# A change to a kernel

A Trainium2 kernel in raw Bass. Each change is traced through the code before it is run; then its result is given, and at the end why.

## The inputs

From the reference program:

~~~python
D_MODEL = 1024
BATCH = 1
SEQ = 256
DEPTH = 2
N_MIXERS = 2
HEAD_DIM = 128
GDN_HEADS = D_MODEL // HEAD_DIM
GDN_CONV = 4
GDN_CHUNK = 64
NSA_Q_HEADS = D_MODEL // HEAD_DIM
NSA_KV_HEADS = NSA_Q_HEADS // 4
CMP_LEN = 32
CMP_STRIDE = 16
SLC_BLOCK = 64
SLC_TOPK = 16
WINDOW = 512
NSA_Q_BLOCK = 64
MEM_TOKENS = 256
MEM_HEADS = 4
NUM_BUCKETS = 32
MAX_DISTANCE = 128
D_FF = ((8 * D_MODEL // 3 + 255) // 256) * 256
FFN_CONV = 3
MEM_WIDTH = MEM_HEADS * HEAD_DIM
MIX_WIDTH = D_MODEL + MEM_WIDTH
GDN_COLS = 4 * GDN_HEADS * HEAD_DIM + 2 * GDN_HEADS
NSA_KV_WIDTH = NSA_KV_HEADS * HEAD_DIM
NSA_COLS = NSA_Q_HEADS * HEAD_DIM + 6 * NSA_KV_WIDTH + 3 * NSA_Q_HEADS
N_GDN = (DEPTH + 1) // 2
N_NSA = DEPTH // 2
EPS = 1e-6
GRID_W = 64
CTX_LEN = 256
HEAD_DIM_2 = 64
ATTN_WIDTH = D_MODEL // 2
N_Q_HEADS = ATTN_WIDTH // HEAD_DIM_2
N_KV_HEADS = 2
Q_GROUP = N_Q_HEADS // N_KV_HEADS
KV_WIDTH = N_KV_HEADS * HEAD_DIM_2
ATTN_SCALE = HEAD_DIM_2 ** -0.5
Q_BLOCK = 128
N_MOD = 9
def setup_inputs(seed=0):
    out = dict(first_inputs(seed))
    for name, value in second_inputs(seed + 1).items():
        if name != "x":
            out[name + "_2"] = value
    return out
def setup_inputs(seed=0):
    import zlib
    import numpy as np
    out = dict(_drawn_inputs(seed))
    spreads = {}
    factors = {'norm_mix_w': 3.047,
     'norm_ffn_w': 2.767,
     'mem_norm_w': 8.0,
     'gdn_norm_w': 4.857,
     'nsa_cmp_pos_k': 8.0,
     'nsa_cmp_pos_v': 10.825,
     'ffn_conv_b': 4.04,
     'ctx_2': 5.216,
     'b_mod_2': 3.765,
     'qk_norm_g_2': 8.0,
     'pool_scale_2': 5.241,
     'v_norm_g_2': 5.536,
     'b_sp_2': 5.444,
     'rel_bias': 2.908}
    for name, (base, spread) in spreads.items():
        noise = np.random.default_rng([zlib.crc32(name.encode()), seed]).standard_normal(out[name].shape)
        drawn = base * np.exp(spread * noise) if base else spread * noise
        out[name] = __import__('jax').numpy.asarray(drawn.astype(out[name].dtype))
    for name, factor in factors.items():
        out[name] = (out[name] * factor).astype(out[name].dtype)
    return out
~~~

## The kernel

This version passes the check below. Parts that the changes do not touch are left out, as marked.

~~~python
import math
import numpy as np
import concourse.bass as bass
from concourse import mybir
F32 = mybir.dt.float32
F32R = mybir.dt.float32r
BF16 = mybir.dt.bfloat16
ALU = mybir.AluOpType
ACT = mybir.ActivationFunctionType
AX_X = mybir.AxisListType.X
P = 128
S = 256
D = 1024
DK = D // P
TT2 = S // P
NH = 8
C = 64
F = 2816
FB = F // P
MEMH = 4
NCMP = (S - 32) // 16 + 1
NMOD = 9 * DK
EPS = 1e-6
SCALE = P ** -0.5
NEG = -1e30
RAW = 3
PAIRS = 2
R = 6
MODS = 4
TILES = 16
BUCKETS = 32
def columns(parts):
    at, out = 0, {}
    for name, width in parts:
        out[name] = (at, at + width)
        at += width
    return out, at
VEC, NVEC = columns([
# ... lines 39 to 42 left out
SMALL, NSMALL = columns([
    ("w_ba", DK * 16), ("w_gate", DK * 24), ("w2_k", P), ("w2_v", P), ("pool_w", 4 * P)])
CST, NCST = columns([
# ... lines 46 to 48 left out
STREAM = [("mem_kv0", 4), ("gdn_in", 18), ("out0", 6), ("ffn0", 33),
# ... lines 50 to 52 left out
NSLOT = sum(n for _, n in STREAM)
class Queue:
    def __init__(self, engine, sem, apart=None):
        self.engine, self.sem, self.n, self.i = engine, sem, 0, None
        self.seen, self.apart = {}, apart
    def wait(self, *ticks):
        for sem, value in ticks:
            if isinstance(value, int):
                if self.seen.get(sem.name, 0) >= value:
                    continue
                self.seen[sem.name] = value
            self.engine.wait_ge(sem, value)
    def done(self, instruction):
        instruction.then_inc(self.sem, 1)
        if self.i is None:
            self.n += 1
            return (self.sem, self.n)
        self.k += 1
        return (self.sem, self.i * self.per + (self.n + self.k))
    def run(self, op, *args, after=(), **kw):
        self.wait(*after)
        if self.apart is not None and self.i is not None:
            self.engine.sem_inc(self.apart, 1)
        return self.done(op(*args, **kw))
    def last(self):
        return (self.sem, self.n)
    def enter(self, i, per):
        self.i, self.per, self.k = i, per, 0
    def leave(self, times):
        assert self.k == self.per
        self.n += times * self.per
        self.i = None
class Ring:
    def __init__(self, raw, high, low, arrived, rounded, split, used):
        self.raw, self.high, self.low = raw, high, low
        self.arrived, self.rounded, self.split_, self.used = arrived, rounded, split, used
        self.g = 0
    def slot(self, i, u):
        at = self.g + u
        high, low = (x[:, at % PAIRS, :].rearrange("p (t c) -> p t c", c=P) for x in (self.high, self.low))
        return (high, low), (self.split_, i * R + (at + 1)), (self.used, i * R + (at + 1))
    def split(self, V, A, i, u):
        at = self.g + u
        A.wait((self.arrived[at % RAW], i * (16 * (R // RAW)) + 16 * (at // RAW + 1)))
        if not isinstance(i, int) or at >= PAIRS:
            A.wait((self.used, i * R + (at - PAIRS + 1)))
        n = TILES * P // 2
        for half in range(2):
            cols = slice(half * n, (half + 1) * n)
            A.engine.activation(self.high[:, at % PAIRS, cols], self.raw[:, at % RAW, cols], ACT.Copy
                                ).then_inc(self.rounded, 1)
            V.wait((self.rounded, i * (2 * R) + (2 * at + 1 + half)))
            last = V.engine.tensor_tensor(self.low[:, at % PAIRS, cols], self.raw[:, at % RAW, cols],
                                          self.high[:, at % PAIRS, cols].bitcast(F32), ALU.subtract)
        last.then_inc(self.split_, 1)
def program(nc, src, weights, y_out, scratch):
    def sbuf(name, shape, dt=F32):
        return nc.alloc_sbuf_tensor(name, [P] + shape, dt)
    V = Queue(nc.vector, nc.alloc_semaphore("vector_done"))
    A = Queue(nc.scalar, nc.alloc_semaphore("scalar_done"), apart=nc.alloc_semaphore("apart"))
    T = Queue(nc.tensor, nc.alloc_semaphore("tensor_done"))
    ring = Ring(sbuf("raw", [RAW, TILES * P]), sbuf("high", [PAIRS, TILES * P], F32R),
                sbuf("low", [PAIRS, TILES * P], F32R), [nc.alloc_semaphore(f"arrived{r}") for r in range(RAW)],
                nc.alloc_semaphore("halves_rounded"), nc.alloc_semaphore("slots_split"),
                nc.alloc_semaphore("slots_used"))
    ve, ac, te = nc.vector, nc.scalar, nc.tensor
    X = sbuf("X", [DK, S])
    SIDE = sbuf("SIDE", [DK, S])
    at_proj = nc.sbuf_base
    PROJ = sbuf("PROJ", [36, S])
    MIX = sbuf("MIX", [12, S])
    KV = sbuf("KV", [DK, S])
    at_areas = nc.sbuf_base
    AR = [sbuf(f"AR{n}", [2048]) for n in range(5)]
    STATE = sbuf("STATE", [NH, P])
    VNEW = sbuf("VNEW", [NH, P])
# ... lines 129 to 134 left out
    RINV = sbuf("RINV", [S])
    RINV2 = sbuf("RINV2", [S])
    zeros = sbuf("zeros", [512], BF16)
    epsc = sbuf("epsc", [4])
    mods = sbuf("mods", [2 * NMOD])
    modc = sbuf("modc", [5 * DK])
    gainA = sbuf("gainA", [DK])
    gainB = sbuf("gainB", [DK])
    tiny = sbuf("tiny", [512])
    XH, XL = (nc.alloc_sbuf_tensor_at(name, [P, 12, S], F32R, offset=at_areas + n * 12 * S * 4)
              for n, name in enumerate(("XH", "XL")))
    HIDH, HIDL = (nc.alloc_sbuf_tensor_at(name, [P, 4, S], F32R, offset=at_proj + n * 4 * S * 4)
                  for n, name in enumerate(("HIDH", "HIDL")))
    BH, BL = (nc.alloc_sbuf_tensor_at(name, [P, 2, 960], F32R, offset=at_areas + n * 2 * 1024 * 4)
              for n, name in enumerate(("BH", "BL")))
    MRING = nc.alloc_sbuf_tensor_at("MRING", [P, MODS, D], F32, offset=at_proj + 8 * S * 4)
    ACC = nc.alloc_psum_tensor("ACC", [P, 4, 512], F32)
    WRK = nc.alloc_psum_tensor("WRK", [P, 4, 512], F32)
    def v_(name, k=0, n=None):
        a, b = VEC[name]
        return vec[:, a + k:(a + k + n if n else b)]
    def s_(name):
        return small[:, SMALL[name][0]:SMALL[name][1]]
    def c_(name):
        return cst[:, CST[name][0]:CST[name][1]]
    ident, ones = c_("ident"), c_("ones")
    def heads(ap, h=NH):
        return ap.rearrange("p (h i) -> p h i", h=h)
    def over_rows(ap, h=NH):
        return ap.unsqueeze(1).broadcast_to([ap.shape[0], h, ap.shape[1]])
    def over_cols(ap, n=P):
        return ap.unsqueeze(2).broadcast_to([ap.shape[0], ap.shape[1], n])
    def flat(ps, a, b):
        return ps[:, a:b, :].rearrange("p b c -> p (b c)")
    def everything():
        return [V.last(), A.last(), T.last(), (ring.used, ring.g)]
    loaded = {}
    def load(name, dst, source):
        loaded[name] = (nc.alloc_semaphore("load_" + name), 16)
        nc.sync.dma_start(dst, source).then_inc(loaded[name][0], 16)
    load("side", SIDE[:, :, :], src["mem"])
    load("vec", vec[:, :], src["vec"])
    load("cst", cst[:, :], src["cst"])
    def fill(n):
        nc.sync.dma_start(ring.raw[:, n % RAW, :], weights[n % NSLOT, :, :]).then_inc(ring.arrived[n % RAW], 16)
    for n in range(RAW):
        fill(n)
# ... lines 182 to 187 left out
    def stream_from(n0, n1):
        full = (n1 - n0) // R
        with nc.sync.Fori(0, full) as i:
            for u in range(R):
                nc.sync.wait_ge(ring.split_, i * R + (n0 + u - RAW + 1))
                nc.sync.dma_start(ring.raw[:, (n0 + u) % RAW, :],
                                  weights[bass.ds(i * R + (n0 + u), 1), :, :].rearrange("a p n -> p (a n)")
                                  ).then_inc(ring.arrived[(n0 + u) % RAW], 16)
        for n in range(n0 + full * R, n1):
            nc.sync.wait_ge(ring.split_, n - RAW + 1)
            fill(n)
    V.run(ve.memset, zeros[:, :], 0.0)
# ... lines 200 to 203 left out
    made = V.last()
    for q in (V, A, T):
        q.wait(made, loaded["vec"], loaded["cst"])
    def mm(out, lhsT, rhs, start=True, stop=True, **kw):
        return te.matmul(out, lhsT, rhs, start=start, stop=stop, **kw)
    def mm3(out, parts, tile, xh, xl, start, stop, **kw):
        high, low = parts
        mm(out, high[:, tile, :], xh, start, False, **kw)
        mm(out, high[:, tile, :], xl, False, False, **kw)
        return mm(out, low[:, tile, :], xh, False, stop, **kw)
    def next_split(i, u):
        at = ring.g + u + PAIRS
        if not isinstance(i, int) or at <= NSLOT:
            ring.split(V, A, i, u + PAIRS)
    def root_table():
        A.run(ac.activation, epsc[:, 2:3], epsc[:, 3:4], ACT.Sqrt)
    def rms_norm(dst, source, gain, after, shift=None, parts=True, blocks=None):
        sq = AR[4][:, :].rearrange("p (k t) -> p k t", t=S)
        sums = WRK[:, 3, 0:S]
        T.wait(*after)
        A.wait(*after)
        for k in range(DK):
            t = A.run(ac.activation, sq[:, k, :], source[:, k, :], ACT.Square, after=[blocks[k]] if blocks else ())
            T.wait(t)
            last = mm(sums, ones, sq[:, k, :], k == 0, k == DK - 1)
        t = A.run(ac.activation, RINV[:, :], sums, ACT.Sqrt, scale=1.0 / D, bias=epsc[:, 0:1], after=[T.done(last)])
        V.wait(*after)
        t = V.run(ve.reciprocal, RINV[:, :], RINV[:, :], after=[t])
        ready = []
        def low_part(k, t):
            ready.append(V.run(ve.scalar_tensor_tensor, XL[:, k, :], dst[:, k, :],
                               0.0 if shift is None else shift[:, k:k + 1], XH[:, k, :].bitcast(F32),
                               ALU.add, ALU.subtract, after=[t]))
        for k in range(DK):
            t = V.run(ve.scalar_tensor_tensor, dst[:, k, :], source[:, k, :], gain[:, k:k + 1], RINV[:, :],
                      ALU.mult, ALU.mult, after=[t] if k == 0 else ())
            if not parts:
                ready.append(t)
                continue
            if k:
                low_part(k - 1, high)
            if shift is None:
                high = A.run(ac.activation, XH[:, k, :], dst[:, k, :], ACT.Copy, after=[t])
            else:
                high = A.run(ac.activation, XH[:, k, :], dst[:, k, :], ACT.Identity, bias=shift[:, k:k + 1], after=[t])
        if parts:
            low_part(DK - 1, high)
        return ready
    def head_norm(blocks, half, divisor, factor, after):
        n = 4 * len(blocks)
        sq = [AR[p // 2][:, (p % 2) * 1024:(p % 2 + 1) * 1024].rearrange("p (k t) -> p k t", t=S) for p in range(4)]
        sel = AR[3][0:16, :].rearrange("p (h c) -> p h c", c=C if half else P)
        made = V.run(ve.tensor_copy, sel[:, 0:16, :], over_cols(ident[0:16, 0:16], C if half else P), after=after)
        sums = WRK[0:16, 3, 0:S]
# ... lines 258 to 278 left out
    def steps(n, body, per):
# ... lines 280 to 290 left out
        ring.g += n
    def project(n, evacuate, reader, per, ready=(), banks=()):
        base, c = reader.n, per[reader]
        def body(i, u):
# ... lines 295 to 298 left out
            else:
                T.wait((reader.sem, i * (R * c) + (base + c * (u - 2))))
            T.wait(made)
            for b in range(2):
                for k in range(DK):
                    if u == 0 and b == 0:
                        T.wait(*ready[k:k + 1])
                    last = mm3(WRK[:, bank, b * S:(b + 1) * S], parts, b * DK + k, XH[:, k, :], XL[:, k, :],
                               k == 0, k == DK - 1)
            last.then_inc(used[0], 1)
            evacuate(i, u, WRK[:, bank, :].rearrange("p (b t) -> p b t", b=2), used)
        steps(n, body, per)
        return [(reader.sem, max(base + c * max(m + 1, 0), 0)) for m in range(n - 3, n)] if n % 3 == 0 else None
    def to_proj(dst, off=0):
        def evacuate(i, u, bank, ready):
            next_split(i, u)
            A.run(ac.activation, dst[:, bass.ds(i * (2 * R) + (2 * u + off), 2), :], bank, ACT.Copy, after=[ready])
        return evacuate
    def open_sums(after):
        T.wait(*after)
        for b in range(4):
            mm(ACC[:, b, :], zeros[:, 0:P], zeros[:, :], skip_group_check=True)
    def add_down(parts, source):
        for kk in range(2):
            for m in range(DK):
                last = mm3(ACC[:, m // 2, (m % 2) * S:(m % 2 + 1) * S], parts, kk * DK + m, *source(kk),
                           False, True, skip_group_check=True)
        return last
    def last_down(parts, source, used):
        ticks = []
        for m in range(DK):
            for kk in range(2):
                last = mm3(ACC[:, m // 2, (m % 2) * S:(m % 2 + 1) * S], parts, kk * DK + m, *source(kk),
                           False, True, skip_group_check=True)
            if m % 2 and m < DK - 1:
                ticks.append(T.done(last))
        last.then_inc(used[0], 1)
        return ticks + [used]
    def out_projection(n, after):
        open_sums(after)
        V.wait(*after)
        A.wait(*after)
        for k in range(n):
            two = slice(2 * k, 2 * k + 2)
            t = A.run(ac.activation, XH[:, two, :], MIX[:, two, :], ACT.Copy)
            V.run(ve.tensor_tensor, XL[:, two, :], MIX[:, two, :], XH[:, two, :].bitcast(F32), ALU.subtract, after=[t])
        first = V.n - n
        root_table()
        for u in range(n):
            parts, made, used = ring.slot(0, u)
            T.wait(made, (V.sem, first + u + 1))
            source = lambda kk: (XH[:, 2 * u + kk, :], XL[:, 2 * u + kk, :])
            if u < n - 1:
                add_down(parts, source).then_inc(used[0], 1)
            else:
                ticks = last_down(parts, source, used)
            next_split(0, u)
        ring.g += n
        return ticks
    def add_sums(dst, ready, gate=None):
        for m in range(DK):
            V.wait(ready[m // 2])
            s = ACC[:, m // 2, (m % 2) * S:(m % 2 + 1) * S]
            if gate is None:
                V.run(ve.tensor_tensor, dst[:, m, :], s, dst[:, m, :], ALU.add)
            else:
                V.run(ve.scalar_tensor_tensor, dst[:, m, :], s, gate[:, m:m + 1], dst[:, m, :], ALU.mult, ALU.add)
        return [(V.sem, V.n - DK + 1 + m) for m in range(DK)]
    def feed_forward(conv, after, vectors=()):
        hid = AR[3][:, 0:4 * S].rearrange("p (j t) -> p j t", t=S)
        open_sums(after)
        V.wait(*after)
        A.wait(*after)
        ca, cv = (3, 4) if conv is not None else (2, 2)
        base_v, base_u = V.n, ring.g
        trips = (FB - 2) // 4
        if vectors:
            modulation_loads(vectors, trips, after)
        def up(i, j, u):
            parts, made, used = ring.slot(i, u)
            bank = WRK[:, j % 4, :]
            if not isinstance(i, int) or j >= 4:
                T.wait((V.sem, i * (4 * cv) + (base_v + cv * (j - 3))))
            T.wait(made)
            for b in range(2):
                for k in range(DK):
                    last = mm3(bank[:, b * S:(b + 1) * S], parts, b * DK + k, XH[:, k, :], XL[:, k, :],
                               k == 0, k == DK - 1)
            last.then_inc(used[0], 1)
            next_split(i, u)
            gate, val, out = bank[:, 0:S], bank[:, S:2 * S], hid[:, j % 4, :]
            if conv is None:
                t = A.run(ac.activation, out, gate, ACT.Silu, after=[used])
            else:
                def col(tap):
                    at = VEC["ffn_conv"][0] + (conv * 3 + tap) * FB if tap < 3 else VEC["ffn_bias"][0] + conv * FB
                    return vec[:, bass.ds(i * 4 + (at + j), 1)]
                t = A.run(ac.activation, out, gate, ACT.Identity, scale=col(2), bias=col(3), after=[used])
                t = V.run(ve.scalar_tensor_tensor, out[:, 1:S], gate[:, 0:S - 1], col(1), out[:, 1:S],
                          ALU.mult, ALU.add, after=[t])
                t = V.run(ve.scalar_tensor_tensor, out[:, 2:S], gate[:, 0:S - 2], col(0), out[:, 2:S],
                          ALU.mult, ALU.add, after=[t])
                t = A.run(ac.activation, out, out, ACT.Silu, after=[t])
            t = V.run(ve.tensor_tensor, out, out, val, ALU.mult, after=[t])
            if not isinstance(i, int) or j >= 4:
                A.wait((ring.used, i * R + (base_u + 3 * ((j - 4) // 2) + 5)))
            t = A.run(ac.activation, HIDH[:, j % 4, :], out, ACT.Copy, after=[t])
            V.run(ve.tensor_tensor, HIDL[:, j % 4, :], out, HIDH[:, j % 4, :].bitcast(F32), ALU.subtract, after=[t])
        def down(i, p, u):
            parts, made, used = ring.slot(i, u)
            T.wait(made, (V.sem, i * (4 * cv) + (base_v + cv * (2 * p + 2))))
            add_down(parts, lambda kk: (HIDH[:, (2 * p + kk) % 4, :], HIDL[:, (2 * p + kk) % 4, :])
                     ).then_inc(used[0], 1)
            next_split(i, u)
        up(0, 0, 0)
        up(0, 1, 1)
        ring.g += 2
        with nc.Fori(0, trips) as i:
            V.enter(i, 4 * cv)
            A.enter(i, 4 * ca)
            for half in range(2):
                for j in range(2):
                    up(i, 2 + 2 * half + j, 3 * half + j)
                    if vectors:
                        modulation_products(vectors, i, 2 * half + j)
                down(i, half, 3 * half + 2)
            V.leave(trips)
            A.leave(trips)
        ring.g += trips * R
        if vectors:
            modulation_rest(vectors, trips)
        down(0, FB // 2 - 1, 0)
        ring.g += 1
        return [(ring.used, ring.g)] * 4
    mod_used = nc.alloc_semaphore("mod_blocks_used")
    mod_arrived = [nc.alloc_semaphore(f"mod_arrived{r}") for r in range(MODS)]
    taken = [0]
    COND = {"c": VNEW[:, :, :].rearrange("p h d -> p (h d)"), "c_ctx": STATE[:, :, :].rearrange("p h d -> p (h d)")}
    def modulation_loads(vectors, trips, after):
        each, first, rest = vectors[0:3]
        n, g = each * trips + rest, taken[0]
        G = Queue(nc.gpsimd, None)
        G.wait(*after)
        def fetch(i, u):
            if not isinstance(i, int) or g + u >= MODS:
                nc.gpsimd.wait_ge(mod_used, i * MODS + (g + u - MODS + 1))
            nc.gpsimd.dma_start(MRING[:, (g + u) % MODS, :],
                                src["wmod"][bass.ds(i * MODS + (first + u), 1), :, :].rearrange("a p k -> p (a k)")
                                ).then_inc(mod_arrived[(g + u) % MODS], 16)
# ... lines 448 to 452 left out
        assert n % MODS == 0
    def modulation_block(vectors, i, per_trip, u):
        what, dst = vectors[3:5]
        g = taken[0] + u
        V.wait((mod_arrived[g % MODS], i * (16 * per_trip // MODS) + 16 * (g // MODS + 1)))
        at = vectors[1] + u
        ve.scalar_tensor_tensor(MRING[:, g % MODS, :], MRING[:, g % MODS, :], 1.0, COND[what], ALU.mult, ALU.mult,
                                accum_out=dst[:, bass.ds(i * per_trip + at, 1)]).then_inc(mod_used, 1)
    def modulation_products(vectors, i, quarter):
        each = vectors[0]
        assert each % MODS == 0
        for b in range(each // 4):
            modulation_block(vectors, i, each, quarter * (each // 4) + b)
    def modulation_rest(vectors, trips):
        each, _, rest = vectors[0:3]
        for u in range(rest):
            modulation_block(vectors, 0, 0, each * trips + u)
        taken[0] += each * trips + rest
    def attend(units):
        copied, weighted = [], []
        for n in range(len(units) + 2):
            if n >= 2:
                T.wait(copied[n - 2])
                if units[n - 2]["values"]:
                    units[n - 2]["values"]()
            if n < len(units):
                scored = units[n]["scores"]()
            if 1 <= n <= len(units):
                u = units[n - 1]
                prob, space = u["prob"], u["space"]
                count, nk = prob.shape[1:3]
                tot = u["stats"][:, count:2 * count]
                t = V.run(ve.reciprocal, tot, tot, after=[weighted[n - 1]])
                if u["gate"] is not None:
                    t = V.run(ve.tensor_tensor, tot, tot, u["gate"], ALU.mult, after=[t])
                t = V.run(ve.tensor_tensor, prob, prob, over_cols(tot, nk), ALU.mult, after=[t])
                T.wait(t)
                kts = nk // P
                for h in range(count):
                    for kt in range(kts):
                        at = h * kts + kt
                        last = te.transpose(space[:, at // 4, (at % 4) * P:(at % 4 + 1) * P],
                                            prob[:, h, kt * P:(kt + 1) * P], ident)
                copied.append(A.run(ac.activation, u["turned"],
                                    flat(space, 0, count * kts // 4).rearrange("p (h k q) -> p h k q", h=count, k=kts),
                                    ACT.Copy, after=[T.done(last)]))
            if n < len(units):
                u = units[n]
                view, prob = u["view"], u["prob"]
                count = view.shape[1]
                mx, tot = u["stats"][:, 0:count], u["stats"][:, count:2 * count]
                t = V.run(ve.tensor_reduce, mx, view, AX_X, ALU.max, after=[scored])
                t = V.run(ve.tensor_scalar, mx, mx, -u["scale"], None, ALU.mult, after=[t])
                for h in range(count):
                    t = A.run(ac.activation, prob[:, h, :], view[:, h, :], ACT.Exp, bias=mx[:, h:h + 1],
                              scale=u["scale"], accum_out=tot[:, h:h + 1], after=[t])
                weighted.append(t)
    def memory_units(qm):
        vtok = MIX[:, 8:12, :].rearrange("p b t -> p (b t)").rearrange("p (m h d) -> p m h d", m=TT2, h=MEMH)
        PT = AR[1][:, :].rearrange("p (h m q) -> p h m q", h=MEMH, m=TT2)
        def unit(a):
            space = WRK[:, 2 * a:2 * a + 2, :]
            def scores():
                for h in range(MEMH):
                    last = mm(space[:, h // 2, (h % 2) * S:(h % 2 + 1) * S], qm[:, h, a * P:(a + 1) * P], KV[:, h, :])
                return T.done(last)
            def values():
                T.wait(V.last())
                for h in range(MEMH):
                    for m in range(TT2):
                        last = mm(ACC[:, h // 2, (h % 2) * S:(h % 2 + 1) * S], vtok[:, m, h, :], PT[:, h, m, :],
                                  m == 0, m == TT2 - 1)
                A.run(ac.activation, MIX[:, 8:12, :], flat(ACC, 0, 2).rearrange("p (h q) -> p h q", h=MEMH), ACT.Copy,
                      after=[T.done(last)])
            return dict(scores=scores, space=space, view=flat(space, 0, 2).rearrange("p (h k) -> p h k", h=MEMH),
                        prob=heads(AR[0][:, a * 1024:(a + 1) * 1024], MEMH), stats=tiny[:, 288 + 16 * a:304 + 16 * a],
                        scale=SCALE, gate=None, turned=PT[:, :, :, a * P:(a + 1) * P], values=values if a else None)
        return [unit(a) for a in range(TT2)]
    def memory_keys(layer):
        mem_n = AR[3][:, :].rearrange("p (k t) -> p k t", t=S)
        t = rms_norm(mem_n, SIDE, v_("mem_norm", layer * DK, DK), [loaded["side"]] + everything())
        project(4, to_proj(KV), A, {A: 1}, ready=t)
        T.wait(A.last())
        for m in range(TT2):
            for h in range(MEMH):
                last = te.transpose(ACC[:, m, h * P:(h + 1) * P], KV[:, MEMH + h, m * P:(m + 1) * P], ident)
        A.run(ac.activation, MIX[:, 8:12, :].rearrange("p b t -> p (b t)"), flat(ACC, 0, 2), ACT.Copy, after=[T.done(last)])
    def gated_delta_mixer():
        H = AR[3][:, :].rearrange("p (k t) -> p k t", t=S)
# ... lines 542 to 546 left out
            def tap(b, j):
                return vec[:, bass.ds(block + (b + VEC["gdn_conv"][0] + j * 3 * NH), 1)]
            def out(b, j=3):
                return PROJ[:, bass.ds(block + b, 1), 3 - j:S].rearrange("p a t -> p (a t)")
# ... lines 551 to 569 left out
        ev = everything()
        qk = [PROJ[:, 4 * n:4 * n + 4, :] for n in range(4)]
        ev = [head_norm(qk, False, 1, lambda n, piece, spread: V.run(
            ve.scalar_tensor_tensor, piece, spread, SCALE if n < 2 else 1.0, piece, ALU.mult, ALU.mult), ev)]
# ... lines 574 to 599 left out
        V.run(ve.tensor_tensor, bg, bg, beta, ALU.mult, after=[ta])
        t = V.run(ve.tensor_tensor, kg, gtot, gc, ALU.subtract)
        small_done = A.run(ac.activation, kg, kg, ACT.Exp, after=[t])
        EA, EG, LT = AR[1], AR[2], AR[3]
        fre = everything()
        eg_done = []
        for a in range(TT2):
            work = heads(AR[0][:, a * 1024:(a + 1) * 1024])
            E = heads(EA[:, a * 1024:(a + 1) * 1024])
            G = heads(EG[:, a * 1024:(a + 1) * 1024])
            L = heads(LT[:, a * 1024:(a + 1) * 1024])
# ... lines 611 to 634 left out
        AT = EA
        gl = tiny[:, 160:192].rearrange("p (n h) -> p n h", n=4)
        for a in range(TT2):
            G = heads(EG[:, a * 1024:(a + 1) * 1024])
# ... lines 639 to 681 left out
        KB, KD, VB = AR[3], AR[2], AR[0]
        U = PROJ[:, 16:24, :].rearrange("p b t -> p (b t)")
        WT = PROJ[:, 8:16, :].rearrange("p b t -> p (b t)")
        done = V.last()
# ... lines 686 to 714 left out
        ready = [V.last(), A.last()]
# ... lines 716 to 745 left out
        ev = everything()
# ... lines 747 to 750 left out
        V.run(ve.tensor_tensor, o, o, z, ALU.mult, after=[t, tz])
    def sparse_mixer():
        H = AR[3][:, :].rearrange("p (k t) -> p k t", t=S)
        t = rms_norm(H, X, v_("norm_mix", DK, DK), everything())
        T.wait(*t, loaded["tab"], loaded["onehot"])
        last = mm(WRK[0:NH, 3, :], tab[0:BUCKETS + 1, :], onehot[0:BUCKETS + 1, :])
        line = AR[4][0:NH, 0:512]
        t = A.run(ac.activation, line, WRK[0:NH, 3, :], ACT.Copy, after=[T.done(last)])
        put, got = nc.alloc_semaphore("bias_line_stored"), nc.alloc_semaphore("bias_table_loaded")
# ... lines 760 to 776 left out
        ev = everything()
# ... lines 778 to 794 left out
        for n in range(2):
            for s in range(2):
                u = 2 * n + s
                parts, made, used = ring.slot(0, u)
                T.wait(made, (V.sem, V.n - 1 + n))
                for l in range(16):
                    at = slice((s * 16 + l) * 30, (s * 16 + l) * 30 + 30)
# ... lines 802 to 804 left out
                    last = mm(WRK[0:30, n, 0:P], BH[:, n, at], low[:, l, :], False, s == 1 and l == 15)
                last.then_inc(used[0], 1)
                next_split(0, u)
            hid_t = small_[0:30, 384 + n * P:384 + (n + 1) * P]
            T.wait(A.run(ac.activation, hid_t, WRK[0:30, n, 0:P], ACT.Silu, after=[used]))
            t = T.done(te.transpose(WRK[:, 2 + n, 0:30], hid_t, ident[0:30, 0:30]))
            A.run(ac.activation, hidden[n], WRK[:, 2 + n, 0:30], ACT.Copy, after=[t])
# ... lines 812 to 828 left out
        PCT = MIX[:, 0:8, :]
# ... lines 830 to 871 left out
            def scores():
                y0 = P * (1 - a)
                for b in range(2):
                    mm(sc[:, 2 * b:2 * b + 2, :], flip, table[:, g * 4 + 2 * b:g * 4 + 2 * b + 2, y0:y0 + nk],
                       skip_group_check=True)
                for h in range(4):
                    last = mm(sc[:, h, :], q[:, g * 4 + h, a * P:(a + 1) * P], kvp[:, kblock, 0:nk], False, True,
                              skip_group_check=True)
                return T.done(last)
            def values():
                for h in range(4):
                    mm(out[:, g * 4 + h, :], vtok[:, 0, j, :], PTs[:, h, 0, :], False, True, skip_group_check=True)
                    last = mm(out[:, g * 4 + h, P:S], vtok[:, 1, j, :], PTs[:, h, 1, P:S], False, True,
                              skip_group_check=True)
                if j >= 2:
                    V.run(ve.tensor_copy, MIX[:, 4 * g:4 * g + 4, :], out[:, 4 * g:4 * g + 4, :], after=[T.done(last)])
# ... lines 888 to 890 left out
        attend([unit(j, a) for j in range(4) for a in range(TT2)] + memory_units(qm))
    def modulation_of(layer, part, which):
        if which == "c_ctx":
            return modc[:, part * DK:(part + 1) * DK]
        return mods[:, layer * NMOD + part * DK:layer * NMOD + (part + 1) * DK]
    def add_bias(dst, first, n):
        V.run(ve.tensor_tensor, dst, dst, v_("b_mod", first, n), ALU.add, after=[(mod_used, taken[0])])
    def modulated(source, layer, n, which, blocks):
        dst = AR[3][:, :].rearrange("p (k t) -> p k t", t=S)
        ev = everything()
        V.run(ve.scalar_tensor_tensor, gainA[:, :], modulation_of(layer, 3 * n + 1, which), 1.0,
              v_("norm_g", (layer * 3 + n) * DK, DK), ALU.add, ALU.mult, after=ev)
        return rms_norm(dst, source, gainA, ev if blocks is None else ev[1:], modulation_of(layer, 3 * n, which), blocks=blocks)
    def half_ffn(stream, layer, n, which, blocks=None, vectors=()):
        modulated(stream, layer, n, which, blocks)
        gate = tiny[:, 320:328]
        V.run(ve.tensor_scalar, gate, modulation_of(layer, 3 * n + 2, which), 0.5, None, ALU.mult)
        ready = feed_forward(None, everything(), vectors)
        return add_sums(stream, ready, gate)
    def attention_and_pool(blocks):
        KK = PROJ[:, 4:8, :].rearrange("p b t -> p (b t)").rearrange("p (g t) -> p g t", g=2)
        VT = PROJ[:, 8:10, :].rearrange("p b t -> p (b t)")
        pool = PROJ[:, 10:14, :]
        T.wait(*modulated(SIDE, 0, 1, "c_ctx", None))
        def keys_values(w):
            def evacuate(i, u, bank, ready):
                next_split(i, u)
                block = 2 * u
# ... lines 919 to 931 left out
        project(2, keys_values(0), A, {A: 1})
        T.wait(*modulated(X, 0, 1, "c", None), A.last())
        base = A.n
        for u in range(6):
            parts, made, used = ring.slot(0, u)
            if u >= 3:
                T.wait((A.sem, base + (1, 3, 4)[u - 3]))
            T.wait(made)
            for b in range(2):
                if u == 5 and b == 1:
                    continue
                for k in range(DK):
                    last = mm3(WRK[:, u % 3, b * S:(b + 1) * S], parts, b * DK + k, XH[:, k, :], XL[:, k, :],
                               k == 0, k == DK - 1)
            last.then_inc(used[0], 1)
            keys_values(1)(0, u, WRK[:, u % 3, :].rearrange("p (b t) -> p b t", b=2), used)
        ring.g += 6
        ev = everything()
        sq = AR[0]
        ev = [head_norm([PROJ[:, 0:4, :], PROJ[:, 4:8, :]], True, C, lambda n, piece, spread: V.run(
            ve.scalar_tensor_tensor, piece, spread, v_("qk_norm", n, 1), piece, ALU.mult, ALU.mult), ev)]
        T.wait(*ev)
        for b in range(4):
            mm(WRK[:, b // 2, (b % 2) * S:(b % 2 + 1) * S], c_("rope"), PROJ[:, b, :])
# ... lines 956 to 961 left out
        for dst, part in ((PROJ[:, 0:4, :], turn[:, 0:4, :]), (KK[:, :, S:2 * S], turn[:, 4:6, :])):
# ... lines 963 to 965 left out
        ev = everything()
        T.wait(*ev)
        for kt in range(4):
            last = te.transpose(WRK[:, 3, kt * P:(kt + 1) * P], VT[:, kt * P:(kt + 1) * P], ident)
# ... lines 970 to 975 left out
            def scores():
                for h in range(4):
                    part = slice(((g * 4 + h) % 2) * C, ((g * 4 + h) % 2 + 1) * C)
                    last = mm(space[:, h, :], PROJ[part, (g * 4 + h) // 2, a * P:(a + 1) * P], KK[part, g, :])
                return T.done(last)
            def values():
                for h in range(4):
                    part = slice(((g * 4 + h) % 2) * C, ((g * 4 + h) % 2 + 1) * C)
                    for kt in range(4):
                        last = mm(WRK[part, h // 2, 0:S], vtok[:, kt, g * C:(g + 1) * C], PTs[:, h, kt, :],
                                  kt == 0, kt == 3)
                T.wait(A.run(ac.activation, MIX[:, 2 * g:2 * g + 2, :], WRK[:, 0:2, 0:S], ACT.Copy, after=[T.done(last)]))
# ... lines 988 to 991 left out
        ev = everything()
# ... lines 993 to 995 left out
        V.run(ve.memset, pa, 0.0, after=ev)
# ... lines 997 to 1015 left out
    def gmlp(blocks):
        T.wait(*modulated(X, 1, 1, "c", blocks))
        def gelu(i, u, bank, ready):
            next_split(i, u)
            A.run(ac.activation, PROJ[:, bass.ds(i * (2 * R) + 2 * u, 2), :], bank, ACT.Gelu_apprx_tanh, after=[ready])
        project(8, gelu, A, {A: 1})
        u, v = PROJ[:, 0:8, :], PROJ[:, 8:16, :]
        VN = AR[3][:, :].rearrange("p (k t) -> p k t", t=S)
# ... lines 1024 to 1045 left out
    H = AR[3][:, :].rearrange("p (k t) -> p k t", t=S)
    G = nc.gpsimd
    memory_keys(0)
    gated_delta_mixer()
    G.wait_ge(V.sem, V.n)
    G.wait_ge(T.sem, T.n)
    for name in ("c", "c_ctx"):
        loaded[name] = (nc.alloc_semaphore("load_" + name), 16)
        G.dma_start(COND[name], src[name].partition_broadcast(P)).then_inc(loaded[name][0], 16)
    T.wait(*everything())
    A.wait(*everything())
    attend(memory_units(PROJ[:, 32:36, :]))
    blocks = add_sums(X, out_projection(6, everything()))
    t = rms_norm(H, X, v_("norm_ffn", 0, DK), everything()[1:], blocks=blocks)
    for name in ("c", "c_ctx"):
        t = A.run(ac.activation, COND[name], COND[name], ACT.Silu, after=[loaded[name]])
    blocks = add_sums(X, feed_forward(0, everything(), (8, 0, 0, "c_ctx", modc)))
    memory_keys(1)
    sparse_mixer()
    load_side = nc.alloc_semaphore("in_context")
    nc.scalar.wait_ge(V.sem, V.n)
    nc.scalar.wait_ge(T.sem, T.n)
    nc.scalar.dma_start(SIDE[:, :, :], src["ctx"]).then_inc(load_side, 16)
    loaded["w_sp"] = (nc.alloc_semaphore("load_w_sp"), 16)
    nc.scalar.wait_ge(A.sem, A.n)
    nc.scalar.dma_start(KV[:, 0:4, :], src["w_sp"].rearrange("p (k t) -> p k t", t=S)).then_inc(loaded["w_sp"][0], 16)
    blocks = add_sums(X, out_projection(6, everything()))
    rms_norm(H, X, v_("norm_ffn", DK, DK), everything()[1:], blocks=blocks)
    blocks = add_sums(X, feed_forward(1, everything(), (8, 0, 0, "c", mods)))
    rms_norm(H, X, v_("final_norm"), everything(), parts=False)
    V.run(ve.tensor_copy, X[:, :, :], H, after=[V.last()])
    add_bias(modc[:, :], 0, 5 * DK)
    add_bias(mods[:, 0:5 * DK], 0, 5 * DK)
    V.wait(V.last())
    for q_ in (V, A):
        q_.wait((load_side, 16))
    half_ffn(SIDE, 0, 0, "c_ctx", vectors=(8, 40, 0, "c", mods))
    half_ffn(X, 0, 0, "c", vectors=(8, 80, 0, "c", mods))
    add_bias(mods[:, 5 * DK:15 * DK], 5 * DK, 10 * DK)
    V.wait(V.last())
    blocks = attention_and_pool(None)
    blocks = half_ffn(X, 0, 2, "c", blocks, vectors=(4, 120, 4, "c", mods))
    add_bias(mods[:, 15 * DK:18 * DK], 15 * DK, 3 * DK)
    G.wait_ge(mod_used, taken[0])
    loaded["bsp"] = (nc.alloc_semaphore("load_bsp"), 16)
    G.dma_start(VNEW[0:1, :, :].rearrange("p h d -> p (h d)"), src["bsp"].unsqueeze(0)).then_inc(loaded["bsp"][0], 16)
    V.wait(V.last())
    blocks = half_ffn(X, 1, 0, "c", blocks)
    blocks = gmlp(blocks)
    half_ffn(X, 1, 2, "c", blocks)
    assert ring.g == NSLOT
    stored = nc.alloc_semaphore("out_stored")
    nc.sync.wait_ge(V.sem, V.n)
    nc.sync.dma_start(y_out, X[:, :, :]).then_inc(stored, 16)
    nc.sync.wait_ge(stored, 16)
# ... lines 1101 to 1123 left out
    half = 32
# ... lines 1125 to 1147 left out
def fm(x):
    x = np.asarray(x)
    return x.reshape(-1, P).T
def in_slots(w):
    n = w.shape[1] // 256
    return w.reshape(DK, P, n, 2, P).transpose(2, 1, 3, 0, 4).reshape(n, P, TILES * P)
def up_slots(w):
    return w.reshape(DK, P, 2, FB, P).transpose(3, 1, 2, 0, 4).reshape(FB, P, TILES * P)
def down_slots(w):
    return w.reshape(-1, 2, P, D).transpose(0, 2, 1, 3).reshape(-1, P, TILES * P)
def ffn_slots(up, down):
    u, d = up_slots(up), down_slots(down)
    order = [u[0:2]]
    for p in range(1, FB // 2):
        order += [u[2 * p:2 * p + 2], d[p - 1:p]]
    return np.concatenate(order + [d[FB // 2 - 1:]])
def kernel(**inputs):
# ... lines 1165 to 1174 left out
    parts = {
        "mem_kv0": in_slots(g["mem_w_kv"][0]),
        "gdn_in": in_slots(np.concatenate([gdn[:, :4096], gdn[:, 4112:]], axis=1)),
        "out0": down_slots(g["w_out"][0]),
        "ffn0": ffn_slots(g["ffn_w_up"][0], g["ffn_w_down"][0]),
        "mem_kv1": in_slots(g["mem_w_kv"][1]),
# ... lines 1181 to 1188 left out
    parts.update(ffn2c=ff[0, 0], ffn2=ff[0, 0], ffn3=ff[0, 1], ffn4=ff[1, 0], ffn5=ff[1, 1])
# ... lines 1190 to 1216 left out
    aps = {k: nc.dram_tensor("in_" + k, a.shape, F32, kind="ExternalInput").ap() for k, a in arrays.items()}
    y = nc.dram_tensor("y", (P, DK, S), F32, kind="ExternalOutput").ap()
    scratch = nc.dram_tensor("bias_line", (NH, 512), F32, kind="Internal").ap()
# ... lines 1220 to 1223 left out
~~~

## The check

Each version is built for the chip and then run in the instruction-level simulator with its race detector on. The run must end, and the outputs must be finite and agree with the reference within bounds. A version can fail by a data race, a semaphore race, a deadlock, NaN or inf, wrong values, a read of memory that it has not written, or a refusal by the build. The simulator fills memory that was never written with NaN and refuses most reads of bytes that still belong to an earlier tile.

## Change 1, to the kernel above

~~~diff
--- before.py
+++ after.py
@@ -91,20 +91,22 @@
         at = self.g + u
         high, low = (x[:, at % PAIRS, :].rearrange("p (t c) -> p t c", c=P) for x in (self.high, self.low))
         return (high, low), (self.split_, i * R + (at + 1)), (self.used, i * R + (at + 1))
-    def split(self, V, A, i, u):
+    def split(self, V, A, i, u, halves=(0, 1)):
         at = self.g + u
-        A.wait((self.arrived[at % RAW], i * (16 * (R // RAW)) + 16 * (at // RAW + 1)))
-        if not isinstance(i, int) or at >= PAIRS:
-            A.wait((self.used, i * R + (at - PAIRS + 1)))
+        if 0 in halves:
+            A.wait((self.arrived[at % RAW], i * (16 * (R // RAW)) + 16 * (at // RAW + 1)))
+            if not isinstance(i, int) or at >= PAIRS:
+                A.wait((self.used, i * R + (at - PAIRS + 1)))
         n = TILES * P // 2
-        for half in range(2):
+        for half in halves:
             cols = slice(half * n, (half + 1) * n)
             A.engine.activation(self.high[:, at % PAIRS, cols], self.raw[:, at % RAW, cols], ACT.Copy
                                 ).then_inc(self.rounded, 1)
             V.wait((self.rounded, i * (2 * R) + (2 * at + 1 + half)))
             last = V.engine.tensor_tensor(self.low[:, at % PAIRS, cols], self.raw[:, at % RAW, cols],
                                           self.high[:, at % PAIRS, cols].bitcast(F32), ALU.subtract)
-        last.then_inc(self.split_, 1)
+        if 1 in halves:
+            last.then_inc(self.split_, 1)
 def program(nc, src, weights, y_out, scratch):
     def sbuf(name, shape, dt=F32):
         return nc.alloc_sbuf_tensor(name, [P] + shape, dt)
@@ -215,27 +217,44 @@
         at = ring.g + u + PAIRS
         if not isinstance(i, int) or at <= NSLOT:
             ring.split(V, A, i, u + PAIRS)
+    owed = []
+    def later_split():
+        if ring.g + PAIRS - 1 <= NSLOT:
+            owed.extend([0, 1])
+    def owed_split(n):
+        for half in owed[:n]:
+            ring.split(V, A, 0, PAIRS - 1, (half,))
+        del owed[:n]
     def root_table():
         A.run(ac.activation, epsc[:, 2:3], epsc[:, 3:4], ACT.Sqrt)
-    def rms_norm(dst, source, gain, after, shift=None, parts=True, blocks=None):
+    def root_mean_square(dst, source, after, blocks=None):
         sq = AR[4][:, :].rearrange("p (k t) -> p k t", t=S)
         sums = WRK[:, 3, 0:S]
+        A.wait(*after)
+        V.wait(*after)
         T.wait(*after)
-        A.wait(*after)
         for k in range(DK):
             t = A.run(ac.activation, sq[:, k, :], source[:, k, :], ACT.Square, after=[blocks[k]] if blocks else ())
-            T.wait(t)
-            last = mm(sums, ones, sq[:, k, :], k == 0, k == DK - 1)
-        t = A.run(ac.activation, RINV[:, :], sums, ACT.Sqrt, scale=1.0 / D, bias=epsc[:, 0:1], after=[T.done(last)])
-        V.wait(*after)
-        t = V.run(ve.reciprocal, RINV[:, :], RINV[:, :], after=[t])
+            if k % 2:
+                T.wait(V.run(ve.tensor_tensor, sq[:, k, :], sq[:, k - 1, :], sq[:, k, :], ALU.add, after=[t]))
+                last = mm(sums, ones, sq[:, k, :], k == 1, k == DK - 1)
+        t = T.done(last)
+        owed_split(1)
+        t = A.run(ac.activation, dst, sums, ACT.Sqrt, scale=1.0 / D, bias=epsc[:, 0:1], after=[t])
+        return V.run(ve.reciprocal, dst, dst, after=[t])
+    def rms_norm(dst, source, gain, after, shift=None, parts=True, blocks=None):
+        t = root_mean_square(RINV[:, :], source, after, blocks)
+        ready = normed(dst, source, gain, RINV, t, shift, parts)
+        owed_split(1)
+        return ready
+    def normed(dst, source, gain, rinv, t, shift=None, parts=True):
         ready = []
         def low_part(k, t):
             ready.append(V.run(ve.scalar_tensor_tensor, XL[:, k, :], dst[:, k, :],
                                0.0 if shift is None else shift[:, k:k + 1], XH[:, k, :].bitcast(F32),
                                ALU.add, ALU.subtract, after=[t]))
         for k in range(DK):
-            t = V.run(ve.scalar_tensor_tensor, dst[:, k, :], source[:, k, :], gain[:, k:k + 1], RINV[:, :],
+            t = V.run(ve.scalar_tensor_tensor, dst[:, k, :], source[:, k, :], gain[:, k:k + 1], rinv[:, :],
                       ALU.mult, ALU.mult, after=[t] if k == 0 else ())
             if not parts:
                 ready.append(t)
@@ -350,10 +369,10 @@
             source = lambda kk: (XH[:, 2 * u + kk, :], XL[:, 2 * u + kk, :])
             if u < n - 1:
                 add_down(parts, source).then_inc(used[0], 1)
-            else:
-                ticks = last_down(parts, source, used)
-            next_split(0, u)
+                next_split(0, u)
         ring.g += n
+        ticks = last_down(parts, source, used)
+        later_split()
         return ticks
     def add_sums(dst, ready, gate=None):
         for m in range(DK):
@@ -364,9 +383,8 @@
             else:
                 V.run(ve.scalar_tensor_tensor, dst[:, m, :], s, gate[:, m:m + 1], dst[:, m, :], ALU.mult, ALU.add)
         return [(V.sem, V.n - DK + 1 + m) for m in range(DK)]
-    def feed_forward(conv, after, vectors=()):
+    def feed_forward(conv, after, vectors=(), ready=(), beside=None):
         hid = AR[3][:, 0:4 * S].rearrange("p (j t) -> p j t", t=S)
-        open_sums(after)
         V.wait(*after)
         A.wait(*after)
         ca, cv = (3, 4) if conv is not None else (2, 2)
@@ -382,6 +400,8 @@
             T.wait(made)
             for b in range(2):
                 for k in range(DK):
+                    if isinstance(i, int) and j == 0 and b == 0:
+                        T.wait(*ready[k:k + 1])
                     last = mm3(bank[:, b * S:(b + 1) * S], parts, b * DK + k, XH[:, k, :], XL[:, k, :],
                                k == 0, k == DK - 1)
             last.then_inc(used[0], 1)
@@ -413,6 +433,7 @@
         up(0, 0, 0)
         up(0, 1, 1)
         ring.g += 2
+        open_sums(after)
         with nc.Fori(0, trips) as i:
             V.enter(i, 4 * cv)
             A.enter(i, 4 * ca)
@@ -427,9 +448,18 @@
         ring.g += trips * R
         if vectors:
             modulation_rest(vectors, trips)
-        down(0, FB // 2 - 1, 0)
+        if beside is not None:
+            beside()
+        if conv is not None or not beside:
+            root_table()
+        parts, made, used = ring.slot(0, 0)
+        T.wait(made, (V.sem, base_v + cv * FB))
+        ticks = last_down(parts, lambda kk: (HIDH[:, (FB - 2 + kk) % 4, :], HIDL[:, (FB - 2 + kk) % 4, :]), used)
         ring.g += 1
-        return [(ring.used, ring.g)] * 4
+        later_split()
+        if beside is not None:
+            owed_split(2)
+        return ticks
     mod_used = nc.alloc_semaphore("mod_blocks_used")
     mod_arrived = [nc.alloc_semaphore(f"mod_arrived{r}") for r in range(MODS)]
     taken = [0]
@@ -897,16 +927,17 @@
         V.run(ve.tensor_tensor, dst, dst, v_("b_mod", first, n), ALU.add, after=[(mod_used, taken[0])])
     def modulated(source, layer, n, which, blocks):
         dst = AR[3][:, :].rearrange("p (k t) -> p k t", t=S)
-        ev = everything()
+        ev = everything() if blocks is None else []
         V.run(ve.scalar_tensor_tensor, gainA[:, :], modulation_of(layer, 3 * n + 1, which), 1.0,
               v_("norm_g", (layer * 3 + n) * DK, DK), ALU.add, ALU.mult, after=ev)
-        return rms_norm(dst, source, gainA, ev if blocks is None else ev[1:], modulation_of(layer, 3 * n, which), blocks=blocks)
-    def half_ffn(stream, layer, n, which, blocks=None, vectors=()):
-        modulated(stream, layer, n, which, blocks)
+        return rms_norm(dst, source, gainA, ev, modulation_of(layer, 3 * n, which), blocks=blocks)
+    def half_ffn(stream, layer, n, which, blocks=None, vectors=(), ready=None, beside=None):
+        free = everything()
         gate = tiny[:, 320:328]
-        V.run(ve.tensor_scalar, gate, modulation_of(layer, 3 * n + 2, which), 0.5, None, ALU.mult)
-        ready = feed_forward(None, everything(), vectors)
-        return add_sums(stream, ready, gate)
+        V.run(ve.tensor_scalar, gate, modulation_of(layer, 3 * n + 2, which), 0.5, None, ALU.mult, after=[V.last()])
+        if ready is None:
+            ready = modulated(stream, layer, n, which, blocks)
+        return add_sums(stream, feed_forward(None, free, vectors, ready, beside), gate)
     def attention_and_pool(blocks):
         KK = PROJ[:, 4:8, :].rearrange("p b t -> p (b t)").rearrange("p (g t) -> p g t", g=2)
         VT = PROJ[:, 8:10, :].rearrange("p b t -> p (b t)")
@@ -1056,10 +1087,12 @@
     A.wait(*everything())
     attend(memory_units(PROJ[:, 32:36, :]))
     blocks = add_sums(X, out_projection(6, everything()))
-    t = rms_norm(H, X, v_("norm_ffn", 0, DK), everything()[1:], blocks=blocks)
+    free = everything()
+    ready = rms_norm(H, X, v_("norm_ffn", 0, DK), [], blocks=blocks)
     for name in ("c", "c_ctx"):
         t = A.run(ac.activation, COND[name], COND[name], ACT.Silu, after=[loaded[name]])
-    blocks = add_sums(X, feed_forward(0, everything(), (8, 0, 0, "c_ctx", modc)))
+    V.wait(t)
+    blocks = add_sums(X, feed_forward(0, free, (8, 0, 0, "c_ctx", modc), ready))
     memory_keys(1)
     sparse_mixer()
     load_side = nc.alloc_semaphore("in_context")
@@ -1070,17 +1103,23 @@
     nc.scalar.wait_ge(A.sem, A.n)
     nc.scalar.dma_start(KV[:, 0:4, :], src["w_sp"].rearrange("p (k t) -> p k t", t=S)).then_inc(loaded["w_sp"][0], 16)
     blocks = add_sums(X, out_projection(6, everything()))
-    rms_norm(H, X, v_("norm_ffn", DK, DK), everything()[1:], blocks=blocks)
-    blocks = add_sums(X, feed_forward(1, everything(), (8, 0, 0, "c", mods)))
-    rms_norm(H, X, v_("final_norm"), everything(), parts=False)
+    free = everything()
+    ready = rms_norm(H, X, v_("norm_ffn", DK, DK), [], blocks=blocks)
+    blocks = add_sums(X, feed_forward(1, free, (8, 0, 0, "c", mods), ready))
+    rms_norm(H, X, v_("final_norm"), [], parts=False, blocks=blocks)
     V.run(ve.tensor_copy, X[:, :, :], H, after=[V.last()])
     add_bias(modc[:, :], 0, 5 * DK)
     add_bias(mods[:, 0:5 * DK], 0, 5 * DK)
     V.wait(V.last())
     for q_ in (V, A):
         q_.wait((load_side, 16))
-    half_ffn(SIDE, 0, 0, "c_ctx", vectors=(8, 40, 0, "c", mods))
-    half_ffn(X, 0, 0, "c", vectors=(8, 80, 0, "c", mods))
+    ready = []
+    def tokens_norm():
+        for q_ in (V, A):
+            q_.wait((ring.used, ring.g))
+        ready.extend(modulated(X, 0, 0, "c", [V.last()] * DK))
+    half_ffn(SIDE, 0, 0, "c_ctx", vectors=(8, 40, 0, "c", mods), beside=tokens_norm)
+    half_ffn(X, 0, 0, "c", vectors=(8, 80, 0, "c", mods), ready=ready)
     add_bias(mods[:, 5 * DK:15 * DK], 5 * DK, 10 * DK)
     V.wait(V.last())
     blocks = attention_and_pool(None)
~~~

### Trace

1. The hunks, in order.
   - `Ring.split` gains `halves`. The arrival and `used` waits run with half 0, and the `split_` increment with half 1.
   - `later_split` and `owed_split` defer one slot's split.
   - `rms_norm` becomes `root_mean_square` plus `normed`. VectorE adds pairs of squares in `sq` (AR[4]), and four matmuls instead of eight go to WRK bank 3.
   - `out_projection` defers its last split.
   - `feed_forward` moves `open_sums` after two `up` calls, waits on `ready`, can run `beside`, and ends with `last_down`.
   - `modulated` and `half_ffn` drop `everything()` when blocks are given, take `free` early and write `gate` earlier.
   - The main program passes `free` and `ready`, adds `V.wait(t)`, and runs X's norm inside SIDE's feed-forward.

2. Does the deferred split name the same slot? The old last call, `next_split(0, n-1)`, gives `at = g_old + n + 1 = g_new + 1`. `ring.split(V, A, 0, PAIRS - 1, ...)` gives `at = g_new + 1`. The guards match: `ring.g + PAIRS - 1 <= NSLOT` is the old `at <= NSLOT`. At the end `ring.g` is NSLOT, so nothing is owed.
   - Half 0 waits `used >= at - 1 = g_new`, the increment of `last_down`.
   - With g_new = 100, `at` is 101, the slot is 1, and the previous occupant, 99, is the hundredth use. ScalarE waits for 100.
   - `rounded` reaches 203, then 204, and VectorE waits for exactly those. `split_` rises once, after half 1.

3. Is every owed split paid before its slot is read?
   - Each printed `out_projection` is followed by `add_sums` and `rms_norm`, which pays one half after the sums and one at its end.
   - After `feed_forward(0)`, `memory_keys(1)` normalises before `project`. After `feed_forward(1)`, the final norm pays both.
   - SIDE's feed-forward pays with `owed_split(2)` after `last_down`, because its successor has no norm. X's is paid by the first `modulated` in `attention_and_pool`.
   - Later ones are paid by `half_ffn` or `gmlp`. The `out_projection` calls inside `attention_and_pool` and `gmlp` are left out of the print.
   - The DMA refill for `g+1` needs only slot `g-2` split, so no cycle arises there.

4. Are the pair sums ordered? For k=1 VectorE waits for square 1's ScalarE tick, whose count includes square 0, then writes `sq[1]` in place over an identical range. TensorE waits for that add. Starts and stops are k=1 and k=7, and blocks 1, 3, 5, 7 together hold all eight squares. Both inputs are SBUF on the same partitions. The values equal the old sum up to rounding.

5. With `after=[]`, what protects AR[4], RINV and WRK bank 3?
   - After `out_projection`, ScalarE, VectorE and TensorE have each waited for `everything()` at its start, and that function touches only XH, XL, MIX and ACC. XH and XL cover 0 to 24576 bytes of the areas, AR[3] begins at 24576 and AR[4] at 32768, so they do not meet.
   - After `feed_forward`, bank 3 was last read at j=19. TensorE has waited `base_v + cv * FB`, which is 88 or 44 VectorE ticks past the base, so all 22 `up` calls have finished reading.
   - After `feed_forward`, RINV's old readers are VectorE instructions before `add_sums`, and ScalarE waits on `blocks[k]`.
   - XH and XL are rewritten after the Sqrt, which waits on a TensorE tick. The Trainium skill's TensorE page states that matmuls complete in program order, so `last_down`'s reads are over.

6. Does `up` 0 or 1 start too soon without TensorE's old wait at the head? `up` 0 waits `ready[k]` for each k in its first half. Each such tick is the low part, which itself waited for the XH copy. All eight precede `up` 1. Banks 0 and 1 are free by step 5.
   - ScalarE then writes `hid`, in AR[3], where the norm's result lay. Its wait is `used` of `up` 0, which came after `ready[0..7]`, so the low parts have read H.
   - `open_sums(after)` waits `free`, taken after the last `add_sums`, so ACC's readers are done before the zeroing. It still precedes the first `down`.

7. Does `last_down` fit the feed-forward? HID index `(20 + kk) % 4` equals the old `(2p + kk) % 4` for p = 10. Ticks follow m=1, 3, 5, then `used`: four entries for `ready[m // 2]`. VectorE reads bank m//2 only after that bank's final write, while TensorE continues in higher banks. Modulation blocks and splits do not enter `V.n`, so `cv * FB` is exact.

8. `beside`: can TensorE collide on bank 3, or the queues block? `tokens_norm` precedes `last_down`.
   - Its first sums matmul waits on a VectorE add placed after every `up` instruction, so bank 3's readers have finished.
   - VectorE and ScalarE wait `ring.used >= ring.g`, meaning every slot but the final one, all issued earlier on TensorE. No wait points forward.
   - XH is free, since only HIDH and HIDL are still to be read. AR[3]'s `hid` has been consumed: VectorE's HIDL waited on ScalarE's copy.
   - X's `mods` columns 0 to 24 were biased and waited for, while these modulation writes start at 40.
   - `ready` is filled before the X call; `ready is None` is false, so no second norm runs.

9. Is `gate` still right after moving? `tiny[:, 320:328]` has no printed writer between. SIDE's gate is read by its `add_sums` before X's gate is written, and that write waits on `V.last()`. Can that read be stale, as the Trainium skill's VectorE page warns for a same-engine scalar? With a norm, a VectorE self-wait (reciprocal or `everything()`) passes it. With X's ready norm, the HIDH copy waits on a later VectorE tick and HIDL waits on that copy, so the chain covers it. `gainA` is covered by the wait on the reciprocal's tick.

10. COND, MRING and HID: `V.wait(t)` replaces the old cover for both Silu results, since `t` is the later ScalarE tick. MRING and HID overlay PROJ, and `free` includes `ring.used` and every queue's last tick, so earlier PROJ readers and the previous `last_down` are done. `root_table` is called outside the loop, so it does not disturb `A.enter` counts.

11. Weighing. The riskiest new access is X's norm inside SIDE's feed-forward, writing WRK bank 3 and AR[3] without an explicit TensorE wait. It is closed by `T.wait(V.run(ve.tensor_tensor, sq[:, k, :], ...))` and the `ring.used` waits. The remaining doubt lies in unprinted ends of `attention_and_pool` and `gmlp`, whose blocks now carry the whole ordering. No fault was found in the printed lines, so a pass is expected.

Verdict before the run: it passes the check (chance of passing: 85 in 100).

### Result

The version passed the check.

## Why change 1 passed

A near version deadlocked:

~~~text
DeadlockException: Deadlock detected!
simulate(): machine quiescent with 49 timeline(s) still parked — deadlock:
  core 0 I-14322: parked on SemWait { wait: SyncWait { sync_type: semaphore, id: 108, ant_name: Some("slots_split"), wait_mode: sem_ge_reg, wait_value: None, wait_reg: Some("SP_tmp_109") }, receive_overhead_ns: 0 }
  core 0 I-14492: parked on SemWait { wait: SyncWait { sync_type: semaphore, id: 118, ant_name: Some("mod_blocks_used"), wait_mode: sem_ge_reg, wait_value: None, wait_reg: Some("Pool_tmp_8788") }, receive_overhead_ns: 8 }
[cut]
~~~

From that version to this one:

~~~diff
--- before.py
+++ after.py
@@ -458,4 +458,6 @@
         ring.g += 1
         later_split()
+        if beside is not None:
+            owed_split(2)
         return ticks
     mod_used = nc.alloc_semaphore("mod_blocks_used")
~~~

The easiest break is the handover from SIDE's feed-forward to X's. `later_split` leaves slot g+1 unsplit, and two `owed_split(1)` calls in the next norm normally pay for it. X's norm runs as `beside`, before `later_split`, and X's `half_ffn` gets `ready`, so no norm follows the debt. Only `if beside is not None:` with `owed_split(2)` pays it before `up(0, 0, 0)`.

The near version lacks that line. By the code, `rounded` then stands at 2g+2 and `split_` at g+1. `up(0, 0, 0)` can run on slot g, but its `next_split(i, u)` splits slot g+2. VectorE waits for `rounded` 2g+5, while ScalarE's two halves reach only 2g+4. TensorE in `up(0, 1, 1)` waits for `split_` g+2, which that stopped VectorE would have to supply.

The shown waits fit as consequences: a refill on `slots_split` and a Pool fetch on `mod_blocks_used`, which VectorE increments. The list is cut, so the VectorE and TensorE waits are likely, not shown. The deciding rule comes from the code: the counters are cumulative, and slots must be split in order before use. Other new overlaps close as well: `up` waits each `ready[k]`, and `tokens_norm` waits `ring.used`.

On a chip. No chip run of this version is shown, and a pass in the simulator leaves that open.

The trace in hindsight. The forecast was right. Step 3 decided it: SIDE's feed-forward "pays with `owed_split(2)` after `last_down`, because its successor has no norm". The near version's run confirms that this line is needed. Step 11 nevertheless ranked the bank 3 and AR[3] accesses as riskiest.

A statement in step 5 is false: `out_projection` "touches only XH, XL, MIX and ACC". It also writes `epsc[:, 2:3]` through `root_table()` and ring slots through `next_split(0, u)`; neither overlaps AR[4], RINV or WRK bank 3, so the step's conclusion stands.

Step 11's doubt about the unprinted ends of `attention_and_pool` and `gmlp` rested on left-out lines; the pass settles it for the simulator only.

To carry over. When a change defers a ring slot's split to a later function, follow every caller to see that the debt is paid before the slot after it is split or used, above all where a norm that pays has been moved ahead of the debt.
